# A change to a kernel

A Trainium2 kernel in Tile. Each change is traced through the code before it is run; then its result is given, and at the end why.

## The inputs

From the reference program:

~~~python
D_MODEL = 1024
BATCH = 1
SEQ = 512
DEPTH = 2
GRID_W = 64
NORM_EPS = 1e-6
NA_HEADS = 8
NA_HEAD_DIM = 64
NA_WIDTH = NA_HEADS * NA_HEAD_DIM
NA_KH_MAX = 8
NA_KW = 16
SSD_D_INNER = D_MODEL
SSD_HEAD_DIM = 64
SSD_HEADS = SSD_D_INNER // SSD_HEAD_DIM
SSD_GROUPS = 4
SSD_STATE = 128
SSD_CONV = 4
SSD_CHUNK = 128
SSD_CONV_DIM = SSD_D_INNER + 2 * SSD_GROUPS * SSD_STATE
DT_MIN = 0.001
DT_MAX = 0.1
EVEN_SPLITS = [NA_WIDTH, 2 * NA_WIDTH, 3 * NA_WIDTH,
               3 * NA_WIDTH + SSD_D_INNER,
               3 * NA_WIDTH + SSD_D_INNER + SSD_CONV_DIM]
EVEN_IN_WIDTH = 3 * NA_WIDTH + SSD_D_INNER + SSD_CONV_DIM + 2 * SSD_HEADS
EVEN_MIX_WIDTH = NA_WIDTH + SSD_D_INNER
GQA_HEADS = 16
GQA_KV_HEADS = 4
GQA_HEAD_DIM = 64
GQA_Q_WIDTH = GQA_HEADS * GQA_HEAD_DIM
GQA_KV_WIDTH = GQA_KV_HEADS * GQA_HEAD_DIM
ODD_IN_WIDTH = GQA_Q_WIDTH + 2 * GQA_KV_WIDTH
ROPE_THETA = 10000.0
Q_BLOCK = 128
FFN_HIDDEN = -(-8 * D_MODEL // (3 * 256)) * 256
N_ODD = DEPTH // 2
~~~

The reference program's inputs, by name, type and shape:

~~~text
x: float32 [1, 512, 1024]
even_mix_norm: float32 [1, 1024]
even_w_in: float32 [1, 1024, 4640]
na_q_norm: float32 [1, 64]
na_k_norm: float32 [1, 64]
na_rel_bias: float32 [1, 8, 15, 31]
ssd_conv_w: float32 [1, 4, 2048]
ssd_conv_b: float32 [1, 2048]
ssd_dt_bias: float32 [1, 2, 16]
ssd_A_log: float32 [1, 2, 16]
ssd_D: float32 [1, 16]
ssd_out_norm: float32 [1, 1024]
even_w_out: float32 [1, 1536, 1024]
odd_mix_norm: float32 [1, 1024]
odd_w_qkv: float32 [1, 1024, 1536]
gqa_q_norm: float32 [1, 64]
gqa_k_norm: float32 [1, 64]
odd_w_out: float32 [1, 1024, 1024]
ffn_norm: float32 [2, 1024]
ffn_w13: float32 [2, 1024, 5632]
ffn_w2: float32 [2, 2816, 1024]
~~~

## The kernel

This version passes the check below. Parts that the changes do not touch are left out, as marked.

~~~python
from contextlib import ExitStack
import numpy as np
import concourse.bass as bass
import concourse.tile as tile
from concourse import mybir
from concourse._compat import with_exitstack
F32 = mybir.dt.float32
F32R = mybir.dt.float32r
AF = mybir.ActivationFunctionType
ALU = mybir.AluOpType
AX = mybir.AxisListType
PSUM = bass.MemoryType.PSUM
DRAM = bass.MemoryType.DRAM
P = 128
S = 512
D = 1024
KB = D // P
EPS = 1e-6
GRID_W = 64
ROWS = S // GRID_W
NA_H = 8
NA_KW = 16
HD = 64
SSD_H = 16
SSD_G = 4
RG = SSD_H // SSD_G
NCH = 4
FFN_HIDDEN = 2816
HB = FFN_HIDDEN // P
GQ_H = 16
GQ_KV = 4
NEG = -1.0e30
NA_WIN = ((0, 1), (1, 2), (2, 3), (0, 3))
W2_SPLIT = (8, 8, 6)
NSLOT = 12
NA_QUOTA = (12, 12, 10, 10, 8, 8, 6, 6, 6, 6)
DT_STEP = 96
LEAD = (12, 12, 12, 0)
SSD_QUOTA = ((10, 8, 10, 2, 12), (10, 8, 10, 2, 12), (10, 8, 10, 2, 12), (10, 8, 10, 2, 12))
NORM_LAG = (12, 12, 6, 14)
SCRATCH = 2048
SHIFT = 136
PB, HLB = 6, 4
WARM = 10
WR, WH, WL = 2, 3, 3
LNEXP = "natural_log_exp_and_others"
_VEC = [("g_even", 8), ("g_ffn0", 8), ("g_odd", 8), ("g_ffn1", 8), ("conv_w", 64), ("conv_b", 16),
        ("out_norm", 8), ("dskip", 8), ("na_q", 1), ("na_k", 1), ("gq_q", 2), ("gq_k", 2),
        ("a_log", 32), ("dt_b", 32)]
VOFF = {}
_o = 0
for _n, _w in _VEC:
    VOFF[_n] = _o
    _o += _w
NVEC = _o
_CST = [("ident", 128), ("ones", 128), ("le", 128), ("ge", 128), ("bo64", 128), ("bo32", 128), ("sel", 2)]
COFF = {}
_o = 0
for _n, _w in _CST:
    COFF[_n] = _o
    _o += _w
NCST = _o
@with_exitstack
def encoder_kernel(ctx: ExitStack, tc: tile.TileContext, xt, vec, cst, rope, nab, w_v, w_qk, w_dt, w_ssd,
                   w_o0, w_t0, w_fa, w_fb, w_kv, w_gv, w_gq, w_o1, out):
    nc = tc.nc
    V, A, G, T = nc.vector, nc.scalar, nc.gpsimd, nc.tensor
    kp = ctx.enter_context(tc.tile_pool(name="kp", bufs=1))
    xpool = ctx.enter_context(tc.tile_pool(name="xpool", bufs=KB))
    sp = ctx.enter_context(tc.tile_pool(name="sp", bufs=NSLOT))
    xgpool = ctx.enter_context(tc.tile_pool(name="xgpool", bufs=2 * KB))
    wsp = ctx.enter_context(tc.tile_pool(name="wsp", bufs=1))
    sm = ctx.enter_context(tc.tile_pool(name="sm", bufs=3))
    dp = ctx.enter_context(tc.tile_pool(name="dp", bufs=1, space=DRAM))
    pp = ctx.enter_context(tc.tile_pool(name="pp", bufs=1, space=PSUM))
    V.memset(sm.tile([P, SHIFT], F32, name="shift", tag="shift", bufs=1)[:, 0:1], 0.0)
    BANKS = {"p": 2, "x": 1, "s": 2, "t": 2, "c": 1}
    turns = {"p": ["p", "p", "x"]}
    def bank(name, tag="p"):
        if tag in turns:
            turns[tag].append(turns[tag].pop(0))
            tag = turns[tag][-1]
        return pp.tile([P, S], F32, name=name, tag=f"p{tag}", bufs=BANKS[tag])
    def slot(name, dt=F32):
        return sp.tile([P, S], dt, name=name, tag="s")
    def xslot(name, dt=F32):
        return xpool.tile([P, S], dt, name=name, tag="x")
    def xgslot(name):
        return xgpool.tile([P, S], F32R, name=name, tag="xg")
    def laner(pool):
        def lane(name, tag, bufs, dt=F32, cols=S):
            return pool.tile([P, cols], dt, name=name, tag=tag, bufs=bufs)
        return lane
    def small(name, cols, bufs=3, parts=P, dt=F32):
        return sm.tile([parts, cols], dt, name=name, tag=f"sm_{name}", bufs=bufs)
    def f(ap):
        return ap.bitcast(F32)
    cstt = kp.tile([P, NCST], F32, name="cstt")
    vect = kp.tile([P, NVEC], F32, name="vect")
    epst = kp.tile([P, 1], F32, name="epst")
    V.memset(epst, EPS)
    def cs(n, w=None):
        o = COFF[n]
        return cstt[:, o:o + (w or dict(_CST)[n])]
    def vc(n, i=0, w=1):
        o = VOFF[n] + i
        return vect[:, o:o + w]
    ident, ones = cs("ident"), cs("ones")
    ones_r = kp.tile([P, P], F32R, name="ones_r")
    def sum_rows(ps, sq, name, eng=V):
        hi, lo = slot(f"{name}_qh", F32R), slot(f"{name}_ql", F32R)
        A.activation(hi, sq, AF.Copy)
        eng.tensor_tensor(lo, sq, f(hi), ALU.subtract)
        T.matmul(ps, ones_r, lo, start=True, stop=False)
        T.matmul(ps, ones_r, hi, start=False, stop=True)
    def load_w(src, cols, name, eng=None):
        hi = wsp.tile([P, 1024], F32R, name=f"{name}_h", tag="wh", bufs=WH)
        lo = wsp.tile([P, 1024], F32R, name=f"{name}_l", tag="wl", bufs=WL)
        raw = wsp.tile([P, 1024], F32, name=f"{name}_r", tag="wr", bufs=WR)[:, 0:cols]
        parts = src if isinstance(src, list) else [src]
        for n, part in enumerate(parts):
            w = cols // len(parts)
            nc.sync.dma_start(raw[:, n * w:(n + 1) * w], part)
        A.activation(hi[:, 0:cols], raw, AF.Copy)
        (eng or V).tensor_tensor(lo[:, 0:cols], raw, f(hi)[:, 0:cols], ALU.subtract)
        return hi, lo
    def mm3(ps, w, wc, x, xc, first, last, wn=P):
        (wh, wl), (xh, xl) = w, x
        a, b = slice(wc, wc + wn), xc
        T.matmul(ps, wl[:, a], xh[:, b], start=first, stop=False)
        T.matmul(ps, wh[:, a], xl[:, b], start=False, stop=False)
        T.matmul(ps, wh[:, a], xh[:, b], start=False, stop=last)
    ALL = slice(0, S)
    def stream(blocks, ahead):
        ws = []
        for n, (_, matmuls) in enumerate(blocks):
            while len(ws) < min(len(blocks), n + 1 + ahead):
                ws.append(blocks[len(ws)][0]())
            yield from matmuls(ws[n])
    def project(ps, src, xg, name, eng=None):
        w = load_w(src, 1024, name, eng)
        for k in range(KB):
            mm3(ps, w, k * P, xg[k], ALL, k == 0, k == KB - 1)
    def prep(xt, g, name, mk=xgslot):
        hi, lo = mk(f"{name}_xh"), mk(f"{name}_xl")
        A.activation(hi, xt, AF.Copy, scale=g)
        V.scalar_tensor_tensor(lo, xt, g, f(hi), ALU.mult, ALU.subtract)
        return hi, lo
    def accsq(acc, xt, name, eng=V):
        if acc is None:
            acc = slot(f"{name}_acc")
            A.activation(acc, xt, AF.Square)
            return acc
        sq = slot(f"{name}_sq")
        A.activation(sq, xt, AF.Square)
        eng.tensor_tensor(acc, acc, sq, ALU.add)
        return acc
    def rsqrt_wide(ps, inv, name):
        m = slot(f"{name}_m")
        A.activation(m, ps, AF.Identity, scale=inv, bias=epst)
        return rsqrt_tile(m, name)
    def rsqrt_tile(m, name):
        r = slot(f"{name}_r")
        t = slot(f"{name}_t")
        A.activation(r, m, AF.Ln)
        A.activation(r, r, AF.Exp, scale=-0.5)
        A.activation(t, r, AF.Square)
        V.tensor_tensor(t, t, m, ALU.mult)
        V.tensor_scalar(t, t, -0.5, 1.5, ALU.mult, ALU.add)
        V.tensor_tensor(r, r, t, ALU.mult)
        return r
    def rsqrt_small(m, r, t):
        A.activation(r, m, AF.Ln)
        A.activation(r, r, AF.Exp, scale=-0.5)
        V.tensor_tensor(t, r, r, ALU.mult)
        V.tensor_tensor(t, t, m, ALU.mult)
        V.tensor_scalar(t, t, -0.5, 1.5, ALU.mult, ALU.add)
        V.tensor_tensor(r, r, t, ALU.mult)
    def bcast_rstd(acc, name):
        ps = bank(f"{name}_ss", "c")
        sum_rows(ps, acc, name)
        return rsqrt_wide(ps, 1.0 / D, name)
    res = [None] * KB
    def even_mixer(lp):
        lane = laner(lp)
        def mixslot(name):
            return lane(name, "mix", 20, F32R)
# ... lines 188 to 191 left out
        for _ in range(WARM):
            T.matmul(warm[:, 0:P], zt, zt, start=True, stop=True)
        nc.sync.dma_start(vect, vec)
        xe, vws = [], []
        early = []
        for n in range(2):
            t = lp.tile([P, 6, S], F32R, name=f"early{n}", tag="grp", bufs=3)
            early += [t[:, i] for i in range(6)]
        early += [mixslot(f"early{n}") for n in range(12, 16)]
        for k in range(KB):
            res[k] = xslot(f"x{k}")
            nc.sync.dma_start(res[k], xt[k])
            c, kk = k // 2, k % 2
            if kk == 0:
                vws.append(wsp.tile([P, 1024], F32, name=f"wv{c}_r", tag="wr", bufs=WR))
            nc.sync.dma_start(vws[c][:, kk * S:(kk + 1) * S], w_v[c, :, kk * S:(kk + 1) * S])
        nc.sync.dma_start(cstt, cst)
        A.activation(ones_r, ones, AF.Copy)
        vps = [bank(f"vps{t}", "st"[t // 2]) for t in range(4)]
        wrap = [[slot(f"wrap{i}_{j}", F32R) for j in range(2)] for i in range(2)]
        acc = None
        for k in range(KB):
            c, kk = k // 2, k % 2
            xe.append(prep(res[k], vc("g_even", k), f"e{k}", lambda name: early.pop(0)))
            if kk == 0:
                wh = wsp.tile([P, 1024], F32R, name=f"wv{c}_h", tag="wh", bufs=WH)
                wl = wsp.tile([P, 1024], F32R, name=f"wv{c}_l", tag="wl", bufs=WL)
            ws_ = slice(kk * S, (kk + 1) * S)
            A.activation(wh[:, ws_], vws[c][:, ws_], AF.Copy)
            V.tensor_tensor(wl[:, ws_], vws[c][:, ws_], f(wh)[:, ws_], ALU.subtract)
            for i in range(2):
                wt, w0_ = wrap[i][k // 4], (k % 4) * P
# ... lines 224 to 226 left out
            for t in (1, 2, 3, 0):
                if t:
                    parts.append((t, *(x_[:, t * P - 64:t * P + 64] for x_ in xe[k])))
                else:
                    parts.append((t, *(w_[k // 4][:, (k % 4) * P:(k % 4 + 1) * P] for w_ in wrap)))
            for n in range(3):
                for t, xh, xl in parts:
                    x_, w_ = ((xh, wh), (xl, wh), (xh, wl))[n]
                    T.matmul(vps[t], x_, w_[:, ws_], start=k + n == 0, stop=k == KB - 1 and n == 2)
        for k in range(KB):
            acc = accsq(acc, res[k], "e")
        pst = bank("rstdt", "c")
        for t in range(1, 4):
            T.matmul(pst[:, t:t + 1], acc[:, t * P - 64:t * P + 64], ones[:, 0:1], start=True, stop=True)
        T.matmul(pst[0:64, 0:1], acc[:, 448:512], ones[:, 0:1], start=True, stop=True)
        T.matmul(pst[64:128, 0:1], acc[:, 0:64], ones[:, 0:1], start=True, stop=True)
        rt, rtm, rtt = small("rt", 8, 1), small("rtm", 4, 1), small("rtt", 4, 1)
        V.tensor_scalar(rtm, pst[:, 0:4], 1.0 / D, EPS, ALU.mult, ALU.add)
        rsqrt_small(rtm, rt[:, 0:4], rtt)
        V.tensor_copy(rt[0:64, 4:8], rt[64:128, 0:4])
        V.tensor_copy(rt[64:128, 4:7], rt[0:64, 1:4])
        V.tensor_copy(rt[64:128, 7:8], rt[0:64, 0:1])
        rstd = bcast_rstd(acc, "rp")
        vt = []
        for t in range(4):
            v = slot(f"vt{t}")
            A.activation(v, vps[t], AF.Copy, scale=rt[:, t:t + 1])
            vt.append(v)
        rs2 = small("rs2", 4, 1)
        V.tensor_tensor(rs2, rt[:, 4:8], rt[:, 4:8], ALU.mult)
        def v3(t):
            return t.rearrange("p (a h) -> p a h", a=4)
        def pi(t):
            return t.rearrange("p (r g c) -> p g r c", r=8, g=8, c=8)
        def cols(t):
            return t.rearrange("p (g r c) -> p g r c", r=8, g=8, c=8)
        xn = []
        def normalise(k):
            t = slot(f"n{k}")
            V.tensor_tensor(pi(t), cols(res[k]), cols(rstd), ALU.mult)
            xn.append(prep(t, vc("g_even", k), f"n{k}"))
        HALF = slice(0, 64), slice(64, 128)
        def qk_matmuls(w, name):
            qk_bank.append(bank(name))
            for k in range(KB):
                mm3(qk_bank[-1], w, k * P, xe[k], ALL, k == 0, k == KB - 1)
                yield
        def q_block(w, b):
            yield from qk_matmuls(w, f"qps{b}")
            normalise(2 * b)
            normalise(2 * b + 1)
# ... lines 278 to 319 left out
        def qk_blocks(b):
            yield lambda: load_w(w_qk[b], 1024, f"wq{b}"), lambda w: q_block(w, b)
            yield lambda: load_w(w_qk[4 + b], 1024, f"wk{b}"), lambda w: k_block(w, b)
# ... lines 323 to 384 left out
        W = NCH * 32
# ... lines 386 to 388 left out
        cumd = dp.tile([2, 16, S], F32, name="cumd")
        ecumd = dp.tile([2, 16, S], F32, name="ecumd")
        def d3v(t):
            return t.rearrange("p (c h) -> p c h", c=NCH)
        def dt_path():
            dps = bank("dps")
            raw = wsp.tile([P, 1024], F32, name="wdt_r", tag="wr", bufs=WR)[:, 0:S]
            wdt = wsp.tile([P, 1024], F32R, name="wdt_h", tag="wh", bufs=WH)[:, 0:KB * 96]
# ... lines 397 to 455 left out
        def conv(ps, cb, o):
            A.activation(o, ps, AF.Identity, scale=vc("conv_w", cb * 4 + 2), bias=vc("conv_b", cb))
            for j in (0, 1, 3):
                a, b = max(0, 2 - j), min(S, S + 2 - j)
                V.scalar_tensor_tensor(o[:, a:b], ps[:, a + j - 2:b + j - 2], vc("conv_w", cb * 4 + j), o[:, a:b],
                                       ALU.mult, ALU.add)
        def ssd_blocks(g):
            gt = lp.tile([P, 6, S], F32, name=f"grp{g}", tag="grp", bufs=3)
            conv_cols = (8 + g, 12 + g, 2 * g, 2 * g + 1)
            def matmuls(w, i):
                ps = bank(f"g{g}_{i}")
                for k in range(KB):
                    mm3(ps, w, k * P, xn[k], ALL, k == 0, k == KB - 1)
                    yield
                if i > 3:
                    A.activation(gt[:, i], ps, AF.Copy)
                else:
                    conv(ps, conv_cols[i], gt[:, i])
                if i == 3:
                    si = A.activation(gt, gt, AF.Silu)
                    with tc.issue_after(si.ins):
                        with tc.high_priority():
                            A.preload_act_table_set(LNEXP)
                    ready[g] = gt
# ... lines 480 to 482 left out
        def c4(t):
            return t.rearrange("p (c l) -> p c l", c=NCH)
        def ssd_group(g, gt):
# ... lines 486 to 516 left out
            H = lane(f"H{g}", "hs", 1, cols=3 * S).rearrange("p (n d h e) -> p n d h e", n=3, d=2, h=RG)
# ... lines 518 to 535 left out
            for i in range(2):
                yd = bank(f"yd{g}_{i}", "c")
                es = []
                for hh in range(2):
# ... lines 540 to 546 left out
                    def per_chunk(t):
                        return t[:, :, 16 + h:17 + h].to_broadcast([P, NCH, P])
# ... lines 549 to 551 left out
                    if em:
                        G.tensor_tensor(c4(cbk), c4(cbk), per_chunk(d3v(cum)), ALU.subtract)
                    for c in range(NCH):
                        cc = slice(c * P, (c + 1) * P)
                        jf, jb = c * 32 + h, c * 32 + 16 + h
                        A.activation(m[:, cc], cbl[:, cc], AF.Copy, scale=dt[:, jf:jf + 1])
                        if not mm:
                            V.scalar_tensor_tensor(m[:, cc], cbg[:, cc], dt[:, jb:jb + 1], m[:, cc],
                                                   ALU.mult, ALU.add)
                        A.activation(e[:, cc], cf[:, cc], AF.Identity, bias=ncum[:, jf:jf + 1])
                        if not em:
                            V.scalar_tensor_tensor(e[:, cc], cbk[:, cc], cum[:, jb:jb + 1], e[:, cc],
                                                   ALU.subtract, ALU.min)
                    if mm:
                        V.tensor_tensor(m, m, mb, ALU.add)
                    if em:
                        V.tensor_tensor(e, e, cbk, ALU.min)
                    A.activation(e, e, AF.Exp)
                    V.tensor_tensor(e, e, m, ALU.mult)
                    es.append(e)
                yield 2 + 2 * i
                for c in range(NCH):
                    for hh, e in enumerate(es):
                        T.matmul(yd[64 * hh:64 * hh + 64, c * P:(c + 1) * P],
                                 xtok[i][:, c * P + hh * 64:c * P + hh * 64 + 64], e[:, c * P:(c + 1) * P],
                                 start=True, stop=True)
                y = slot(f"y{g}_{i}")
                V.scalar_tensor_tensor(yd, xT[i], vc("dskip", 2 * g + i), yd, ALU.mult, ALU.add)
                for d in range(2):
                    yo = bank(f"yo{g}_{i}_{d}", "t")
                    ec = lane(f"ec{g}_{i}_{d}", "nb", 2)
                    for hh in range(2):
                        h = g * RG + 2 * i + hh
                        nc.sync.dma_start(ec[64 * hh:64 * hh + 64, :], ecumd[d, h:h + 1, :].to_broadcast([64, S]))
                    for n in range(3):
                        c = n + 1 if d == 0 else 2 - n
                        T.matmul(yo[:, c * P:(c + 1) * P], H[:, n, d, 2 * i:2 * i + 2], cT[:, c * P:(c + 1) * P],
                                 start=True, stop=True)
                    rng = slice(P, S) if d == 0 else slice(0, 3 * P)
                    V.tensor_tensor(ec[:, rng], yo[:, rng], ec[:, rng], ALU.mult)
                    V.tensor_tensor(yd[:, rng], yd[:, rng], ec[:, rng], ALU.add)
                V.tensor_tensor(y, yd, zs[i], ALU.mult)
                ys.append(y)
                if i == 0:
                    yield 3
            ssd_y[g] = ys
        ssd_y = {}
        def ssd_norm(g):
            ys = ssd_y[g]
            sqs = [slot(f"gsq{g}_{i}") for i in range(2)]
            for i in range(2):
                A.activation(sqs[i], ys[i], AF.Square)
            V.tensor_tensor(sqs[0], sqs[0], sqs[1], ALU.add)
            hi, lo = slot(f"gs{g}_qh", F32R), slot(f"gs{g}_ql", F32R)
            A.activation(hi, sqs[0], AF.Copy)
            V.tensor_tensor(lo, sqs[0], f(hi), ALU.subtract)
            yield
            gs = bank(f"gs{g}", "s")
            T.matmul(gs, ones_r, lo, start=True, stop=False)
            T.matmul(gs, ones_r, hi, start=False, stop=True)
            r = rsqrt_wide(gs, 1.0 / 256, f"gn{g}")
            for i in range(2):
                yn = slot(f"yn{g}_{i}")
                V.tensor_tensor(cols(yn), pi(ys[i]), pi(r), ALU.mult)
                ssd_out[2 * g + i] = prep(yn, vc("out_norm", 2 * g + i), f"so{g}_{i}",
                                          mixslot if g < 3 else xgslot)
        def out_blocks():
            for trio in (range(3), range(3, 6), range(6, KB)):
                ps = {}
                for o in trio:
                    ps[o] = bank(f"oA{o}")
                    w = load_w(w_o0[o, :, 0:8 * P], 8 * P, f"wo{o}", V)
                    for k in range(8):
                        mm3(ps[o], w, k * P, (ctx_n + ssd_out)[k], ALL, k == 0, False)
                        yield
                w = load_w([w_o0[o, :, 8 * P:10 * P] for o in trio], 256 * len(trio), f"wq{trio[0]}", V)
                for n, o in enumerate(trio):
                    res[o] = xslot(f"xr{o}")
                    nc.sync.dma_start(res[o], xt[o])
                    for k in range(2):
                        mm3(ps[o], w, (2 * n + k) * P, ssd_out[4 + k], ALL, False, k == 1)
                        yield
                    V.tensor_tensor(res[o], res[o], ps[o], ALU.add)
        blocks = [t for b in range(4) for t in qk_blocks(b)] + [t for g in range(SSD_G) for t in ssd_blocks(g)]
        def both():
            yield from stream(blocks, 1)
            yield from out_blocks()
        fill = both()
        steps, later = [0], []
        def run(n):
            for _ in range(n):
                next(fill, None)
                steps[0] += 1
                if steps[0] == DT_STEP:
                    dt_path()
                if later and steps[0] >= later[0][0]:
                    next(later.pop(0)[1], None)
        run(32)
        for i in range(10):
            n = NA_QUOTA[i]
            cuts = (0, (n + 2) // 3, (2 * n + 2) // 3, n)
            if i < 8:
                while steps[0] < 16 * (i // 2 + 1) + 1:
                    run(1)
                na_scores(i)
            run(cuts[1])
            if i >= 2:
                na_values(i - 2)
            run(cuts[2] - cuts[1])
            if 1 <= i < 9:
                na_transposes(i - 1)
            run(cuts[3] - cuts[2])
        with tc.manual_schedule(engines={mybir.EngineType.PE}):
            for g in range(SSD_G):
                while steps[0] < 64 + 48 * (g + 1) + LEAD[g]:
                    run(1)
                for at in ssd_group(g, ready[g]):
                    run(SSD_QUOTA[g][at])
                norm = ssd_norm(g)
                next(norm)
                later.append((steps[0] + NORM_LAG[g], norm))
            while later:
                run(1)
            for _ in fill:
                pass
        mix = ctx_n + ssd_out
        tail(w_t0, mix[10:], "t0")
    def tail(src, blocks, name):
        ws = [load_w(src[i], 1024, f"w{name}_{i}") for i in range(2)]
        for o in range(KB):
            ps = bank(f"{name}_{o}")
            for k in range(2):
                mm3(ps, ws[o // 4], (o % 4 * 2 + k) * P, blocks[k], ALL, k == 0, k == 1)
            V.tensor_tensor(res[o], res[o], ps, ALU.add)
    def prep_all(gname, name):
        return [prep(res[k], vc(gname, k), f"{name}{k}") for k in range(KB)]
    def sumsq(name, eng=G):
        acc = None
        for k in range(KB):
            acc = accsq(acc, res[k], name, eng)
        return acc
    def ffn(layer, gname, hp):
        hlane = laner(hp)
        turns["f"] = ["p", "s", "t", "x", "s", "t", "p"]
        def fbank(name):
            return bank(name, "f")
        xg = prep_all(gname, f"f{layer}")
        hb = []
        rstd = None
        for i in range(HB):
            gp, up = fbank(f"fg{layer}_{i}"), fbank(f"fu{layer}_{i}")
            project(gp, w_fa[layer, 2 * i], xg, f"wfg{layer}_{i}")
            project(up, w_fa[layer, 2 * i + 1], xg, f"wfu{layer}_{i}")
            if i == 0:
                rstd = bcast_rstd(sumsq(f"f{layer}", V), f"fr{layer}")
            g, s = slot(f"g{layer}_{i}"), slot(f"s{layer}_{i}")
            V.tensor_tensor(g, gp, rstd, ALU.mult)
            A.activation(s, g, AF.Silu)
            V.tensor_tensor(g, up, rstd, ALU.mult)
            V.tensor_tensor(g, g, s, ALU.mult)
            hi, lo = hlane(f"hh{layer}_{i}", "h", 2 * HB, F32R), hlane(f"hl{layer}_{i}", "h", 2 * HB, F32R)
            A.activation(hi, g, AF.Copy)
            V.tensor_tensor(lo, g, f(hi), ALU.subtract)
            hb.append((hi, lo))
        for o in range(KB):
            ps = fbank(f"fo{layer}_{o}")
            k0 = 0
            for j, n in enumerate(W2_SPLIT):
                w = load_w(w_fb[layer, o, :, k0 * P:(k0 + n) * P], n * P, f"wf2{layer}_{o}_{j}")
                for k in range(n):
                    mm3(ps, w, k * P, hb[k0 + k], ALL, k0 + k == 0, k0 + k == HB - 1)
                k0 += n
            V.tensor_tensor(res[o], res[o], ps, ALU.add)
            if layer == 1:
                nc.sync.dma_start(out[o], res[o])
    def odd_mixer(op):
        lane = laner(op)
        tc.keep_in_program_order(A.preload_act_table_set(LNEXP))
        xg = prep_all("g_odd", "o")
        cost, sint = slot("cost"), slot("sint")
        nc.scalar.dma_start(cost, rope[0])
        nc.scalar.dma_start(sint, rope[1])
        def rope_tabs(gn, name, scale=1.0):
            tabs = []
            for tab, gi in ((cost, 0), (sint, 1), (sint, 0), (cost, 1)):
                t = slot(f"{name}_tab")
                V.tensor_scalar(t, tab, vc(gn, gi), scale, ALU.mult, ALU.mult)
                tabs.append(t)
            return tabs
        def rotate(pa, pb, tabs, name):
            outs = []
            for n, (ta, tb, op) in enumerate(((tabs[0], tabs[1], ALU.subtract), (tabs[2], tabs[3], ALU.add))):
                a, b = slot(f"{name}_ra{n}"), slot(f"{name}_rb{n}")
                V.tensor_tensor(a, pa, ta, ALU.mult)
                V.tensor_tensor(b, pb, tb, ALU.mult)
                V.tensor_tensor(a, a, b, op)
                outs.append(a)
            return outs
        def sslot(name):
            return slot(name, F32R)
        def split(t, name, mk=sslot, eng=V):
            hi, lo = mk(f"{name}_sh"), mk(f"{name}_sl")
            A.activation(hi, t, AF.Copy)
            eng.tensor_tensor(lo, t, f(hi), ALU.subtract)
            return hi, lo
        def stack(dst, parts, r):
            for n, src in enumerate(parts):
                nc.sync.dma_start(f(dst)[32 * n:32 * n + 32], f(src)[32 * r:32 * r + 32])
        ktab = rope_tabs("gq_k", "kt")
        pa, pb = bank("kpa"), bank("kpb")
        project(pa, w_kv[0], xg, "wka")
        project(pb, w_kv[1], xg, "wkb")
        acc = sumsq("o")
        ksq = [slot(f"oksq{n}") for n in range(2)]
        for n, ps in enumerate((pa, pb)):
            A.activation(ksq[n], ps, AF.Square)
        V.tensor_tensor(ksq[0], ksq[0], ksq[1], ALU.add)
        ra, rb = rotate(pa, pb, ktab, "k")
        pst = bank("orst", "c")
        for t in range(4):
            T.matmul(pst[:, t:t + 1], acc[:, t * P:(t + 1) * P], ones[:, 0:1], start=True, stop=True)
        rt, rtm, rtt = small("ort", 4, 1), small("ortm", 4, 1), small("ortt", 4, 1)
        V.tensor_scalar(rtm, pst[:, 0:4], 1.0 / D, EPS, ALU.mult, ALU.add)
        rsqrt_small(rtm, rt, rtt)
        ss = bank("oss", "c")
        T.matmul(ss, ones, acc, start=True, stop=True)
        em = slot("oem")
        V.tensor_scalar(em, ss, EPS / D, EPS * EPS, ALU.mult, ALU.add)
        def head_rstd(sq, name):
            ps = bank(f"{name}_ss", "s")
            T.matmul(ps, cs("bo32"), sq, start=True, stop=True)
            m = slot(f"{name}_m")
            V.scalar_tensor_tensor(m, ps, 1.0 / HD, em, ALU.mult, ALU.add)
            return rsqrt_tile(m, name)
        r = head_rstd(ksq[0], "ok")
        for t in (ra, rb):
            V.tensor_tensor(t, t, r, ALU.mult)
        ka, kb_ = (lane(f"kab{n}", "pt", HLB, F32R, 2 * S).rearrange("p (s n) -> p s n", s=2) for n in range(2))
        for t, src in ((ka, ra), (kb_, rb)):
            A.activation(t[:, 0], src, AF.Copy)
            V.tensor_tensor(t[:, 1], src, f(t[:, 0]), ALU.subtract)
        KHL = []
        def stack_k(j):
            t = lane(f"K{j}", "kv", GQ_KV, F32R, 2 * S).rearrange("p (s n) -> p s n", s=2)
            stack(t, (ka, kb_, ka, kb_), j)
            KHL.append(t)
# ... lines 798 to 800 left out
        def ctxslot(name):
            return lane(name, "ctx", 12, F32R)
        later = []
        def after(steps, fn):
            later.append([steps, fn])
        def step(flush=False):
            for item in list(later):
                item[0] -= 1
                if flush or item[0] <= 0:
                    later.remove(item)
                    item[1]()
        def q_blocks(g, eng):
            banks = []
            def matmuls(w):
                banks.append(bank(f"q{g}_{len(banks)}"))
                for k in range(KB):
                    mm3(banks[-1], w, k * P, xg[k], ALL, k == 0, k == KB - 1)
                    yield
                sq = slot(f"oqsq{g}_{len(banks)}")
                A.activation(sq, banks[-1], AF.Square)
                sqs.append(sq)
                if len(sqs) == 2:
                    V.tensor_tensor(sqs[0], sqs[0], sqs[1], ALU.add)
                    after(4, lambda: q_finish(g, banks, sqs[0]))
            sqs = []
            for n in range(2):
                yield (lambda n=n: load_w(w_gq[2 * g + n], 1024, f"wq{g}_{n}", eng)), matmuls
        def q_finish(g, banks, sq):
            ra, rb = rotate(*banks, qtab, f"q{g}")
            r = head_rstd(sq, f"oq{g}")
            eng = G if g else V
            for t in (ra, rb):
                V.tensor_tensor(t, t, r, ALU.mult)
            (ah, al), (bh, bl) = split(ra, f"qa{g}", eng=eng), split(rb, f"qb{g}", eng=eng)
            QS = []
            for j in range(4):
# ... lines 837 to 841 left out
        def scores(i):
            h, u = divmod(i, 2)
            g, j = divmod(h, 4)
            QS = qs_of[g]
            pr = []
            for t in (2 * u, 2 * u + 1):
                sps = bank(f"os{h}_{t}", "s")
                T.matmul(sps, QS[j][:, t * P:(t + 1) * P], KHL[g][:, 1], start=True, stop=False)
                T.matmul(sps, QS[j][:, t * P:(t + 1) * P], KHL[g][:, 0], start=False, stop=True)
                mx, sums = small("omx", 1, 6), small("osum", 1, 6)
                V.tensor_reduce(mx, sps, AX.X, ALU.max, negate=True)
                p_ = lane(f"op{h}_{t}", "p", PB)
                A.activation(p_, sps, AF.Exp, bias=mx, accum_out=sums)
# ... lines 855 to 858 left out
        def transposes(i, kp):
            pr = probs[i]
            pt = bank(f"opt{i}_{kp}", "t")
            for a in range(2):
                for n in range(2):
                    T.transpose(pt[:, a * 256 + n * P:a * 256 + (n + 1) * P],
                                pr[n][:, (2 * kp + a) * P:(2 * kp + a + 1) * P], ident)
            hl = lane(f"opt{i}_{kp}", "pt", HLB, F32R, 2 * S)
            A.activation(hl[:, 0:S], pt, AF.Copy)
            V.tensor_tensor(hl[:, S:2 * S], pt, f(hl[:, 0:S]), ALU.subtract)
            trans[i, kp] = hl
        def values(i, kp):
# ... lines 871 to 889 left out
            if j % 2 == 1:
                ctxb[h // 2] = split(cx, f"cx{h}", xgslot if h >= 12 else ctxslot, V if h >= 14 else G)
        def out_blocks(part):
            def matmuls(w, half):
                while ctxb[2 * part + 1] is None:
                    yield
                for o in range(4 * half, 4 * half + 4):
                    ps = bank(f"o1{part}_{o}")
                    for k in range(2):
                        mm3(ps, w, (o % 4 * 2 + k) * P, ctxb[2 * part + k], ALL, k == 0, k == 1)
                        yield
                    V.tensor_tensor(res[o], res[o], ps, ALU.add)
            for half in range(2):
                yield (lambda half=half: load_w(w_o1[part, half], 1024, f"wo{part}_{half}", G)), \
                    (lambda w, half=half: matmuls(w, half))
        def run(gen, n=None):
            for _ in (gen if n is None else range(n)):
                if n is not None:
                    next(gen, None)
                step()
        run(stream(list(q_blocks(0, V)), 1))
        wv = []
        for c in range(4):
            hi, lo = ctxslot(f"wgvh{c}"), ctxslot(f"wgvl{c}")
            if c % 2 == 0:
                raw = wsp.tile([P, 1024], F32, name=f"wgv{c}_r", tag="wr", bufs=WR)
# ... lines 916 to 939 left out
        blocks = (list(q_blocks(1, G)) + list(q_blocks(2, G)) + list(q_blocks(3, G))
                  + [b for part in range(3) for b in out_blocks(part)])
# ... lines 942 to 963 left out
    with tc.tile_pool(name="lp", bufs=1, reuse_waits="tile") as lp:
        even_mixer(lp)
    with tc.tile_pool(name="hp0", bufs=1, reuse_waits="tile") as hp:
        ffn(0, "g_ffn0", hp)
    with tc.tile_pool(name="op", bufs=1, reuse_waits="tile") as op:
        odd_mixer(op)
    with tc.tile_pool(name="hp1", bufs=1, reuse_waits="tile") as hp:
        ffn(1, "g_ffn1", hp)
_INS = ["xt", "vec", "cst", "rope", "nab", "w_v", "w_qk", "w_dt", "w_ssd", "w_o0", "w_t0", "w_fa", "w_fb",
        "w_kv", "w_gv", "w_gq", "w_o1"]
def _tiles(w, cols=P):
    k, n = w.shape
    return np.ascontiguousarray(w.reshape(k // P, P, n // cols, cols).transpose(2, 1, 0, 3)).reshape(
        n // cols, P, (k // P) * cols)
def _out_tiles(w):
    k = w.shape[0] - 2 * P
    t = w[k:].reshape(2, P, 2, 4, P).transpose(2, 1, 3, 0, 4).reshape(2, P, 1024)
    return _tiles(w[:k]), t
def _consts():
    i = np.arange(P)
    ident = np.eye(P)
    le = i[:, None] <= i[None, :]
    ge = i[:, None] >= i[None, :]
    bo64 = (i[:, None] // 64) == (i[None, :] // 64)
    bo32 = (i[:, None] // 32) == (i[None, :] // 32)
    sel2 = (i[:, None] // 64) == np.arange(2)[None, :]
    return np.concatenate([ident, np.ones((P, P)), le, ge, bo64, bo32, sel2], 1).astype(np.float32)
def _order():
    r8 = np.arange(8)
    return (r8[None, :, None] * GRID_W + r8[:, None, None] * 8 + r8[None, None, :]).reshape(-1)
def _rope():
    t = _order()
    row = (t // GRID_W).astype(np.float32)
    col = (t % GRID_W).astype(np.float32)
    ad = HD // 2
    fr = np.power(np.float32(10000.0), -(np.arange(0, ad, 2, dtype=np.float32) / np.float32(ad))).astype(np.float32)
    ang = np.concatenate([row[:, None] * fr, col[:, None] * fr], -1).astype(np.float32)
    return np.stack([np.tile(np.cos(ang).T, (4, 1)), np.tile(np.sin(ang).T, (4, 1))]).astype(np.float32)
def _layout(x):
# ... lines 1003 to 1014 left out
    v["na_q"] = np.tile(x["na_q_norm"][0], 2)[:, None]
    v["na_k"] = np.tile(x["na_k_norm"][0], 2)[:, None]
    v["gq_q"] = np.tile(x["gqa_q_norm"][0].reshape(32, 2), (4, 1))
    v["gq_k"] = np.tile(x["gqa_k_norm"][0].reshape(32, 2), (4, 1))
    v["a_log"] = np.tile(x["ssd_A_log"][0].reshape(1, 32), (P, 1))
    v["dt_b"] = np.tile(x["ssd_dt_bias"][0].reshape(1, 32), (P, 1))
# ... lines 1021 to 1054 left out
    a["w_fb"] = np.stack([_tiles(x["ffn_w2"][i]) for i in range(2)])
    w = x["odd_w_qkv"][0]
    def pairs(t):
        n = t.shape[1] // 256
        return np.ascontiguousarray(t.reshape(D, n, 4, 32, 2).transpose(0, 1, 4, 2, 3)).reshape(D, n * 256)
# ... lines 1060 to 1064 left out
def kernel(**inputs):
# ... lines 1066 to 1071 left out
    for name in _INS:
        a = lay[name]
        arrays[f"in_{name}"] = a
        args.append(nc.dram_tensor(f"in_{name}", a.shape, F32, kind="ExternalInput").ap())
    args.append(nc.dram_tensor("out_0", (KB, P, S), F32, kind="ExternalOutput").ap())
# ... lines 1077 to 1082 left out
~~~

## The check

Each version is built for the chip and then run in the instruction-level simulator with its race detector on. The run must end, and the outputs must be finite and agree with the reference within bounds. A version can fail by a data race, a semaphore race, a deadlock, NaN or inf, wrong values, a read of memory that it has not written, or a refusal by the build. The simulator fills memory that was never written with NaN and refuses most reads of bytes that still belong to an earlier tile. Tile gives a tile its slot at its first write; tiles of one tag take their slots in the order in which the code first writes them, while other ready work may be reordered; a deadlock over slots is found when the kernel is built.

## Change 1, to the kernel above

~~~diff
--- before.py
+++ after.py
@@ -31,7 +31,7 @@
 GQ_KV = 4
 NEG = -1.0e30
 NA_WIN = ((0, 1), (1, 2), (2, 3), (0, 3))
-W2_SPLIT = (8, 8, 6)
+NCL, MID, UA = 4, 13, 1
 NSLOT = 12
 NA_QUOTA = (12, 12, 10, 10, 8, 8, 6, 6, 6, 6)
 DT_STEP = 96
@@ -124,12 +124,12 @@
         A.activation(hi[:, 0:cols], raw, AF.Copy)
         (eng or V).tensor_tensor(lo[:, 0:cols], raw, f(hi)[:, 0:cols], ALU.subtract)
         return hi, lo
-    def mm3(ps, w, wc, x, xc, first, last, wn=P):
+    def mm3(ps, w, wc, x, xc, first, last, wn=P, skip=False):
         (wh, wl), (xh, xl) = w, x
         a, b = slice(wc, wc + wn), xc
-        T.matmul(ps, wl[:, a], xh[:, b], start=first, stop=False)
-        T.matmul(ps, wh[:, a], xl[:, b], start=False, stop=False)
-        T.matmul(ps, wh[:, a], xh[:, b], start=False, stop=last)
+        T.matmul(ps, wl[:, a], xh[:, b], start=first, stop=False, skip_group_check=skip)
+        T.matmul(ps, wh[:, a], xl[:, b], start=False, stop=False, skip_group_check=skip)
+        T.matmul(ps, wh[:, a], xh[:, b], start=False, stop=last, skip_group_check=skip)
     ALL = slice(0, S)
     def stream(blocks, ahead):
         ws = []
@@ -693,37 +693,227 @@
     def ffn(layer, gname, hp):
         hlane = laner(hp)
         turns["f"] = ["p", "s", "t", "x", "s", "t", "p"]
+        H = S // 2
+        LOH, HIH = slice(0, H), slice(H, S)
+        LW, HW = slice(0, S), slice(S, 2 * S)
         def fbank(name):
             return bank(name, "f")
-        xg = prep_all(gname, f"f{layer}")
-        hb = []
-        rstd = None
-        for i in range(HB):
-            gp, up = fbank(f"fg{layer}_{i}"), fbank(f"fu{layer}_{i}")
-            project(gp, w_fa[layer, 2 * i], xg, f"wfg{layer}_{i}")
-            project(up, w_fa[layer, 2 * i + 1], xg, f"wfu{layer}_{i}")
-            if i == 0:
-                rstd = bcast_rstd(sumsq(f"f{layer}", V), f"fr{layer}")
-            g, s = slot(f"g{layer}_{i}"), slot(f"s{layer}_{i}")
-            V.tensor_tensor(g, gp, rstd, ALU.mult)
-            A.activation(s, g, AF.Silu)
-            V.tensor_tensor(g, up, rstd, ALU.mult)
-            V.tensor_tensor(g, g, s, ALU.mult)
-            hi, lo = hlane(f"hh{layer}_{i}", "h", 2 * HB, F32R), hlane(f"hl{layer}_{i}", "h", 2 * HB, F32R)
-            A.activation(hi, g, AF.Copy)
-            V.tensor_tensor(lo, g, f(hi), ALU.subtract)
-            hb.append((hi, lo))
-        for o in range(KB):
-            ps = fbank(f"fo{layer}_{o}")
-            k0 = 0
-            for j, n in enumerate(W2_SPLIT):
-                w = load_w(w_fb[layer, o, :, k0 * P:(k0 + n) * P], n * P, f"wf2{layer}_{o}_{j}")
-                for k in range(n):
-                    mm3(ps, w, k * P, hb[k0 + k], ALL, k0 + k == 0, k0 + k == HB - 1)
-                k0 += n
-            V.tensor_tensor(res[o], res[o], ps, ALU.add)
-            if layer == 1:
-                nc.sync.dma_start(out[o], res[o])
+        def copy(dst, src, scale=1.0):
+            A.activation(dst, src, AF.Copy, scale=scale)
+        def rest(lo, t, hi):
+            V.tensor_tensor(lo, t, f(hi), ALU.subtract)
+        def split(t, hi, lo):
+            copy(hi, t)
+            rest(lo, t, hi)
+        def pair_of(name, tag, bufs, cols=S):
+            return [hlane(f"{name}{n}{layer}", f"{tag}{n}", bufs, F32R, cols) for n in "hl"]
+        def part(p, cols):
+            return [t[:, cols] for t in p]
+        hb = [None] * HB
+        def hidden(i):
+            mk = (lambda name: hlane(name, "h", 8, F32R)) if i < NCL or 12 <= i < 16 else xgslot
+            hb[i] = [mk(f"h{n}{layer}_{i}") for n in "hl"]
+            return hb[i]
+        def load_fa(n):
+            return load_w(w_fa[layer, n], 1024, f"wf{layer}_{n}")
+        xb, x1, t12, t34 = [], [], [], []
+        def forms(k, r):
+            n = f"{layer}_{k}"
+            xa, xc, ta, tb = (slot(f"{m}{n}") for m in ("xa", "xc", "ta", "tb"))
+            V.scalar_tensor_tensor(xa, res[k], vc(gname, k), r, ALU.mult, ALU.mult)
+            if k % 2 == 0:
+                x1.append(pair_of(f"xa{n}", "xa", 2))
+            cut = part(x1[k // 2], slice(k % 2 * H, k % 2 * H + H))
+            copy(cut[0], xa[:, LOH])
+            V.scalar_tensor_tensor(xc, res[k + 4], vc(gname, k + 4), r, ALU.mult, ALU.mult)
+            b4, t1, t3 = (pair_of(f"{m}{n}", m, 4) for m in ("xb", "ta", "tb"))
+            copy(b4[0], xc)
+            V.tensor_tensor(ta[:, LOH], xa[:, HIH], xa[:, LOH], ALU.subtract)
+            V.tensor_tensor(ta[:, HIH], xc[:, HIH], ta[:, LOH], ALU.subtract)
+            copy(t1[0], ta)
+            V.tensor_tensor(tb[:, LOH], xc[:, HIH], xa[:, HIH], ALU.subtract)
+            V.tensor_tensor(tb[:, HIH], xc[:, LOH], ta[:, HIH], ALU.subtract)
+            copy(t3[0], tb)
+            rest(cut[1], xa[:, LOH], cut[0])
+            rest(b4[1], xc, b4[0])
+            rest(t1[1], ta, t1[0])
+            rest(t3[1], tb, t3[0])
+            xb.append(b4)
+            t12.append(t1)
+            t34.append(t3)
+        def product(ps, w, x, first=False):
+            for k in range(4):
+                if x is x1:
+                    xs, xc = x1[k // 2], slice(k % 2 * H, k % 2 * H + H)
+                else:
+                    xs, xc = x[0][k], x[1]
+                mm3(ps, w, k * P, xs, xc, first and k == 0, k == 3, skip=True)
+        class Fast:
+            def __init__(self, i):
+                self.i, self.n = i, f"{layer}_{i}"
+            def load(self):
+                n = self.n
+                self.gr = wsp.tile([P, 1024], F32, name=f"gr{n}", tag="wr", bufs=WR)
+                self.ur = hlane(f"ur{n}", "ur", 2, F32, 1024)
+                nc.sync.dma_start(self.gr, w_fa[layer, 2 * self.i])
+                nc.sync.dma_start(self.ur, w_fa[layer, 2 * self.i + 1])
+            def w0(self):
+                n, gr, ur = self.n, self.gr, self.ur
+                self.wg = [wsp.tile([P, 1024], F32R, name=f"g{m}{n}", tag=f"w{m}", bufs=b)
+                           for m, b in (("h", WH), ("l", WL))]
+                self.s = [slot(f"s{m}{n}") for m in range(4)]
+                copy(self.wg[0], gr)
+                V.tensor_tensor(self.s[0], gr[:, LW], ur[:, LW], ALU.subtract)
+                V.tensor_tensor(self.s[1], ur[:, LW], ur[:, HW], ALU.add)
+            def w1(self):
+                V.tensor_tensor(self.s[2], self.s[1], self.gr[:, LW], ALU.subtract)
+                rest(self.wg[1], self.gr, self.wg[0])
+            def w2(self):
+                V.tensor_tensor(self.s[3], self.gr[:, HW], self.s[2], ALU.subtract)
+                self.w32 = pair_of(f"sa{self.n}", "ss", 3, 1024)
+                copy(self.w32[0][:, LW], self.s[0])
+                copy(self.w32[0][:, HW], self.s[2])
+            def w3(self):
+                rest(self.w32[1][:, LW], self.s[0], self.w32[0][:, LW])
+                rest(self.w32[1][:, HW], self.s[2], self.w32[0][:, HW])
+            def w4(self):
+                self.w14 = pair_of(f"sb{self.n}", "ss", 3, 1024)
+                copy(self.w14[0][:, LW], self.s[1])
+                copy(self.w14[0][:, HW], self.s[3])
+                rest(self.w14[1][:, LW], self.s[1], self.w14[0][:, LW])
+            def w5(self):
+                rest(self.w14[1][:, HW], self.s[3], self.w14[0][:, HW])
+            def w6(self):
+                self.wu = pair_of(f"ua{self.n}", "ua", UA)
+                split(self.ur[:, HW], *self.wu)
+            def weights(self):
+                for w in (self.w0, self.w1, self.w2, self.w3, self.w4, self.w5, self.w6):
+                    w()
+            def p1(self):
+                n = self.n
+                self.pa, self.pb, self.pc = (fbank(f"f{m}{n}")[:, 0:H] for m in "abc")
+                self.a, self.b, self.u, self.g = (slot(f"{m}{n}") for m in ("sa", "sb", "up", "sl"))
+                product(self.pa, part(self.wg, LW), x1, True)
+            def c11(self):
+                V.tensor_tensor(self.b[:, HIH], self.pc, self.a[:, LOH], ALU.add)
+                A.activation(self.g[:, LOH], self.b[:, HIH], AF.Silu)
+            def p3(self):
+                product(self.pa, part(self.w14, HW), (xb, HIH))
+            def c12(self):
+                A.activation(self.g[:, HIH], self.pa, AF.Silu)
+                V.tensor_tensor(self.u, self.u, self.g, ALU.mult)
+            def h0(self):
+                copy(hidden(self.i)[0], self.u)
+            def h1(self):
+                rest(hb[self.i][1], self.u, hb[self.i][0])
+            def run(self, prev, nxt):
+                if prev:
+                    prev.c11()
+                if nxt:
+                    nxt.w0()
+                self.p1()
+                copy(self.a[:, LOH], self.pa)
+                if nxt:
+                    nxt.w1()
+                if prev:
+                    prev.p3()
+                    prev.c12()
+                if nxt:
+                    nxt.w2()
+                product(self.pb, part(self.w32, LW), (t34, LOH), True)
+                copy(self.b[:, LOH], self.pb)
+                if prev:
+                    prev.h0()
+                if nxt:
+                    nxt.w3()
+                if prev:
+                    prev.h1()
+                product(self.pa, part(self.w32, HW), (t12, HIH))
+                copy(self.a[:, HIH], self.pa)
+                if nxt:
+                    nxt.w4()
+                product(self.pb, self.wu, (t34, HIH))
+                V.tensor_tensor(self.u[:, LOH], self.pb, self.a[:, HIH], ALU.add)
+                if nxt:
+                    nxt.w5()
+                    nxt.w6()
+                product(self.pa, part(self.w14, LW), (t12, LOH))
+                V.tensor_tensor(self.u[:, HIH], self.pa, self.b[:, LOH], ALU.add)
+                product(self.pc, part(self.wg, HW), (xb, LOH), True)
+        def down(lo, hi, splits, final, side):
+            banks = {}
+            def matmuls(o, j, k0, n):
+                def go(w):
+                    if j == 0:
+                        banks[o] = fbank(f"fo{layer}_{o}_{lo}")
+                    for k in range(k0, k0 + n):
+                        mm3(banks[o], w, (k - k0) * P, hb[k], ALL, k == lo, k == hi - 1)
+                    if j == len(splits) - 1:
+                        V.tensor_tensor(res[o], res[o], banks[o], ALU.add)
+                        if final and layer == 1:
+                            nc.sync.dma_start(out[o], res[o])
+                    yield
+                return go
+            blocks = []
+            for o in range(KB):
+                k0 = lo
+                for j, n in enumerate(splits):
+                    blocks.append((lambda o=o, j=j, k0=k0, n=n: load_w(
+                        w_fb[layer, o, :, k0 * P:(k0 + n) * P], n * P, f"wf2{layer}_{o}_{lo}_{j}"),
+                        matmuls(o, j, k0, n)))
+                    k0 += n
+            n = 0
+            for _ in stream(blocks, 1):
+                for fn in side.get(n, ()):
+                    fn()
+                n += 1
+        with tc.manual_schedule(engines={mybir.EngineType.PE, mybir.EngineType.DVE, mybir.EngineType.Activation}):
+            ws = [load_fa(0), load_fa(1)]
+            xg, acc = [], None
+            for k in range(KB):
+                xg.append(prep(res[k], vc(gname, k), f"f{layer}{k}"))
+                acc = accsq(acc, res[k], f"f{layer}", V)
+            rstd = None
+            banks = []
+            for i in range(NCL):
+                nxt = []
+                gp, up = fbank(f"fg{layer}_{i}"), fbank(f"fu{layer}_{i}")
+                for n, ps in enumerate((gp, up)):
+                    for k in range(KB):
+                        mm3(ps, ws[n], k * P, xg[k], ALL, k == 0, k == KB - 1)
+                    if i + 1 < NCL:
+                        nxt.append(load_fa(2 * i + 2 + n))
+                    if i == 0 and n == 0:
+                        rstd = bcast_rstd(acc, f"fr{layer}")
+                g, s = slot(f"g{layer}_{i}"), slot(f"s{layer}_{i}")
+                V.tensor_tensor(g, gp, rstd, ALU.mult)
+                A.activation(s, g, AF.Silu)
+                V.tensor_tensor(g, up, rstd, ALU.mult)
+                V.tensor_tensor(g, g, s, ALU.mult)
+                split(g, *hidden(i))
+                forms(i, rstd)
+                ws = nxt
+            fast = [Fast(i) for i in range(NCL, HB)]
+            fast[0].load()
+            fast[1].load()
+            down(0, NCL, (NCL,), False, {0: [fast[0].weights]})
+            prev = None
+            for n, p in enumerate(fast):
+                nxt = fast[n + 1] if n + 1 < len(fast) else None
+                p.run(prev, nxt)
+                if n + 2 < len(fast):
+                    fast[n + 2].load()
+                prev = p
+                if p.i == MID:
+                    def fin(p=p):
+                        p.c11()
+                        p.p3()
+                        p.c12()
+                        p.h0()
+                        p.h1()
+                    down(NCL, 12, (8,), False, {0: [fin]})
+                    prev = None
+            down(12, HB, (5, 5), True, {0: [lambda: (prev.c11(), prev.p3(), prev.c12(), prev.h0(), prev.h1())]})
     def odd_mixer(op):
         lane = laner(op)
         tc.keep_in_program_order(A.preload_act_table_set(LNEXP))
~~~

### Trace

1. The diff, hunk by hunk.
- Constants: `W2_SPLIT` goes; `NCL, MID, UA = 4, 13, 1` arrive.
- `mm3`: gains `skip`, passed on as `skip_group_check`.
- `ffn` helpers: `hp` tag `h` is cut to 8 slots; new `hp` tags `xah/xal` (2), `xbh/xbl`, `tah/tal`, `tbh/tbl` (4), `ur` (2, 1024 columns), `ssh/ssl` (3, 1024 columns), `uah/ual` (1). `hidden` takes some tiles from tag `xg`.
- `Fast`: `gr` in tag `wr` (`WR` = 2), `wg` in tags `wh`/`wl` (3 each), eight tiles of tag `s`, three half banks `pa, pb, pc`.
- `down`: streams `w_fb` through `load_w` one block ahead and runs side work between blocks.
- Driver: a `manual_schedule` over PE, DVE and ACT; blocks 0 to 3 plain, 4 to 21 through `Fast`, three calls of `down`.

2. Does `hp` fit? Per partition in KiB: `h` 16, `xa*` 8, `xb*/ta*/tb*` 6×4×2 = 48, `ur` 8, `ss*` 24, `ua*` 4. That is 108, against 88 before. Resident pools: `xpool` 16, `sp` 24, `xgpool` 32, `wsp` 8×4 = 32, which is 104. In bytes: 212 × 1024 = 217,088; `kp` 3,080 + 792 + 4 + 512 = 4,388; `shift` 544; the printed `small` tiles under 1,000. The sum is about 223,000. The Trainium skill, "SBUF — State Buffer", gives 224 KiB = 229,376 active bytes, and about 208 KiB with the usual 16 KiB descriptor scratch. With a 2,048-byte scratch the limit would be 227,328 and the sum fits. The use of `SCRATCH` and any further `small` tiles lie in left-out lines, so the total cannot be closed; no refusal follows from the printed lines.

3. Is the seven-product algebra right? Name A11 = `gr[:, LW]`, A12 = `gr[:, HW]`, A21 = `ur[:, LW]`, A22 = `ur[:, HW]`; B11, B12 are the halves of `xa`, B21, B22 those of `xc`.
- `s[0]` = A11−A21, `s[1]` = A21+A22, `s[2]` = s1−A11, `s[3]` = A12−s2.
- `ta` = (T1 = B12−B11, T2 = B22−T1); `tb` = (T3 = B22−B12, B21−T2).
- `pa` = A11·B11, saved in `a[:, LOH]`; plus s2·T2, saved in `a[:, HIH]`; plus s1·T1; plus s3·B22 in `p3`, the gate's high half.
- `pb` = s0·T3, saved in `b[:, LOH]`; plus A22·(B21−T2).
- `pc` = A12·B21, and `c11` adds A11·B11: the gate's low half.
- Up, low half: `pb + a[:, HIH]` expands to A21·B11 + A22·B21. High half: `pa + b[:, LOH]` expands to A21·B12 + A22·B22.
All four quadrants match, and `rstd` enters once, in `forms`.

4. Do the reads of `pa` in mid-accumulation break the sums? Each of `pa, pb, pc` is its own `[P, S]` bank and gets `start=True` only in its first `product`. The Trainium skill, "PSUM — Partial Sum Buffer", allows a synchronised read of a partial sum inside a group, and only TensorE changes the written-bits. Each VectorE add has one PSUM input. The operands are legal.

5. Plain phase, i = 0 to 3. `load_fa(0)`, `load_fa(1)` take both `wr` slots and free them after their splits. `wh` holds two tiles plus the first of `nxt`; the second of `nxt` is written after the `gp` matmuls free a slot, so three suffice. Tag `xg` holds 16 of 16 until the matmuls of i = 3. Tag `h` fills to 8 of 8 at i = 3. Tag `s` peaks at `rstd`, `g`, `s`, `xa`, `xc`, `ta`, `tb`, below 12. This phase can be scheduled.

6. The hand-over to `Fast`. The driver runs:
`fast[0].load()`, `fast[1].load()`, `down(0, NCL, (NCL,), False, {0: [fast[0].weights]})`.
Each `load` does `self.gr = wsp.tile(..., tag="wr", bufs=WR)` and `nc.sync.dma_start(self.gr, ...)`. After the two calls `gr` of block 4 and `gr` of block 5 hold `wr` slots 1 and 2 of 2. `down` then enters `stream(blocks, 1)`: at n = 0, `len(ws) < 2` loads blocks 0 and 1 before any yield. `load_w` allocates `raw` with `tag="wr"`, first written after the two `gr` tiles. The question: who frees a `wr` slot for the `raw` of block 0?

7. The readers of `gr`. For block 4 they are `copy(self.wg[0], gr)` and the `s[0]` subtract in `w0`, `s[2]` and `rest(self.wg[1], self.gr, ...)` in `w1`, and `s[3]` in `w2`. All of them come from `fast[0].weights`, which `side.get(0)` calls only after the first yield, that is, after both `load_w` calls and the matmuls of block 0. For block 5 they come later still, as `nxt.w0()` to `nxt.w2()` in `fast[0].run`.

8. Can the scheduler hoist those readers? `self.wg[0]` has `tag=f"w{m}"` with m = "h", so tag `wh`. Its first write, `copy(self.wg[0], gr)`, follows in code the first write of block 0's `hi`, `A.activation(hi[:, 0:cols], raw, AF.Copy)`, also tag `wh`. Tiles of one tag are first written in code order. The chain is:
- the DMA into block 0's `raw` needs a `wr` slot;
- a slot frees only when every reader of one `gr` is done, `copy(self.wg[0], gr)` among them;
- that copy follows the write of block 0's `hi` in tag `wh`;
- that write reads `raw`.
The same holds for `gr` of block 5, whose `wg[0]` is written later again, and tag `wl` repeats the chain through `rest(self.wg[1], ...)`. The cycle rests on tag order alone, whatever `manual_schedule` adds. No slot ever frees: a deadlock over `wr`, in layer 0.

9. The middle `down(NCL, 12, (8,), ...)`, at `p.i == 13` (n = 9). `gr` of block 14 was consumed by `nxt.w2()` in that run; only `gr` of block 15, from `fast[11].load()`, holds a `wr` slot. One slot remains for `raw`, which is enough. `wg` of block 14 holds one `wh` slot and the stream uses two. `hb[4..11]` exist, since `hb[11]` is written in the run of block 12. This call closes, and the contrast shows that step 8 turns on the second early load.

10. The last `down(12, HB, (5, 5), ...)`. Block 0 reads `hb[12..16]`; the side work then writes `hb[21]`; block 1 reads `hb[17..21]` after it. `hb[12..15]` reuse tag `h`, freed by the first `down`; `hb[16..21]` take 12 `xg` slots, freed by the middle one. `out[o]` is stored after the last add of layer 1.

11. Remaining tags in a steady run. `s`: four tiles of `prev`, four of `self`, four of `nxt.s` make 12 of 12 at most. `ua*` with one slot: `nxt.w6()` comes after `product(self.pb, self.wu, ...)`, its last reader. `ss*`: the new `w14` is the fourth tile and follows the last read of the old `w32`. Banks: seven consecutive `fbank` calls cover p, s, t, x, s, t, p, and at most six are live.

12. Weighing. The arithmetic, the operand rules and the later slot counts close. One fault is certain on every schedule: the cycle of steps 6 to 8, where two `gr` tiles fill tag `wr` and their readers stand behind a `load_w` that needs a third slot. A refusal for space is possible, depends on left-out lines, and ranks below it. The forecast is a deadlock over slots, found when the kernel is built, at the first `down` of layer 0.

Verdict before the run: it deadlocks (chance of passing: 3 in 100).

### Result

The version deadlocked.

~~~text
DeadlockException: Deadlock detected!
Tile ur0_6_4448 (needed by I-4450, InstDMACopy from kernel.py::759) is waiting for a slot of tag 'ur' of pool 'hp0' (bufs=2); all of that tag's slots are held by ur0_4_4140, ur0_5_4144.
Tile wf20_0_0_0_r_4149 (needed by I-4150, InstDMACopy from kernel.py::123) is waiting for a slot of tag 'wr' of pool 'wsp' (bufs=2); all of that tag's slots are held by gr0_4_4139, gr0_5_4143.
If the tiles on a line above must be live at the same time, raise bufs= for their tag or give some of them another tag.
  line 1267, in kernel: with _tile.TileContext(nc) as tc:
~~~

## Trying a fix

Steps 6 to 8 found this fault: `gr0_4_4139` and `gr0_5_4143` fill both `wr` slots, so `wf20_0_0_0_r_4149` waits at I-4150. On the other line, `ur0_6_4448` waits behind the unread `ur0_4_4140` and `ur0_5_4144`. Moving the second early load past the first `down` restores one slot.

~~~diff
--- before.py
+++ after.py
@@ -896,6 +896,6 @@
             fast = [Fast(i) for i in range(NCL, HB)]
             fast[0].load()
+            down(0, NCL, (NCL,), False, {0: [fast[0].weights]})
             fast[1].load()
-            down(0, NCL, (NCL,), False, {0: [fast[0].weights]})
             prev = None
             for n, p in enumerate(fast):
~~~

Only `gr` of block 4 is held when the stream starts; the `raw` tiles of blocks 0 and 1 take turns in the other `wr` slot until `weights` frees the first. Tags `wh` and `wl` then hold at most two stream tiles and one `wg`. Block 5 loads before `nxt.w0()` reads it. No tile or byte is added. A risk left is one the deadlock hid: the rounding of the seven-product form. Chance of passing: 82 in 100.

The patched version passed the check.

The run confirms that the version builds and agrees with the reference in the simulator; it was not run on a chip. For the check the patch cures the fault: one `wr` slot stays open for the first `down`. It gives up the early load of block 5 beside that stream. The middle `down`, with block 15 already loaded, needed no mending. Whether tag `ur` alone would have stuck was not tested.

## Why change 1 failed

The deciding rule is in the check's description: tiles of one tag are first written in the order in which the code writes them. It ties the readers of `gr`, through tag `wh`, to the stream's own splits; that link is read from the code. Before the change `ffn` loaded into `wr` only through `load_w`, which splits each `raw` right after its DMA, so the slots freed in turn.

On a chip. The build stops while the instructions are being ordered, so no program exists and nothing reaches a chip.

The trace in hindsight. Steps 6 to 8 decided it and hold. The trace did not foresee the message's `ur` line, which is likely a consequence: the readers of the two held tiles stand behind the stuck instructions. Step 2 left the space open; the patched version has the same pools and tiles and passed, which settles it and bears out the algebra of step 3. It also keeps block 15's load before the middle `down`, so step 9 is now run and holds. Step 8's "tag order alone" is argued from the code; the message does not show it.

To carry over. When a change prefetches tiles into a tag that a streaming loader also uses, count the prefetched tiles against `bufs` at the loader's next allocation. If they fill the tag, check whether all the readers of at least one of them can run before that loader's own writes.
